# A change to a kernel

A Trainium2 kernel in raw Bass for eight cores. Each change is traced through the code before it is run; then its result is given, and at the end why.

## The inputs

From the reference program:

~~~python
D_MODEL = 1024
BATCH = 2
SEQ = 16384
DEPTH = 1
DEC_BATCH = 32
DEC_SEQ = 32
PAST_LEN = 2048
D_MIX = D_MODEL
W_A = D_MIX // 2
W_B = D_MIX - W_A
CONV_W = 3
HIST_C = CONV_W - 1
POOL_WINDOWS = (2, 4, 8, 16)
N_GROUPS_B = len(POOL_WINDOWS)
GC = W_B // N_GROUPS_B
HIST_P = max(POOL_WINDOWS) - 1
PLE_DIM = 256
PROJ_W = 4 * W_A + 2 * W_B
EPS = 1e-6
def setup_inputs(seed: int = 0) -> dict:
    key = jax.random.key(seed)
    ks = jax.random.split(key, 20)
    f32 = jnp.float32
    nrm = lambda k, shape, s: jax.random.normal(k, shape, f32) * s
    return {
        "x_prompt": nrm(ks[0], (BATCH, SEQ, D_MODEL), 1.0),
        "x_sample": nrm(ks[1], (DEC_BATCH, DEC_SEQ, D_MODEL), 1.0),
        "cache_conv": nrm(ks[2], (DEPTH, DEC_BATCH, HIST_C, W_A), 1.0),
        "cache_pool": nrm(ks[3], (DEPTH, DEC_BATCH, HIST_P, W_B), 1.0),
        "p_prompt": nrm(ks[4], (DEPTH, BATCH, SEQ, PLE_DIM), 1.0),
        "p_sample": nrm(ks[5], (DEPTH, DEC_BATCH, DEC_SEQ, PLE_DIM), 1.0),
        "g_mix": 1.0 + nrm(ks[6], (DEPTH, D_MODEL), 0.05),
        "w_in": nrm(ks[7], (DEPTH, D_MODEL, PROJ_W), D_MODEL ** -0.5),
        "conv_w": nrm(ks[8], (DEPTH, CONV_W, W_A), CONV_W ** -0.5),
        "conv_b": nrm(ks[9], (DEPTH, W_A), 0.02),
        "pool_w": nrm(ks[10], (DEPTH, N_GROUPS_B, GC, GC), GC ** -0.5),
        "pool_scale": 1.0 + nrm(ks[11], (DEPTH, W_B), 0.1),
        "w_out": nrm(ks[12], (DEPTH, D_MIX, D_MODEL), D_MIX ** -0.5),
        "g_ple": 1.0 + nrm(ks[13], (DEPTH, D_MODEL), 0.05),
        "w_ple_gate": nrm(ks[14], (DEPTH, D_MODEL, D_MODEL), D_MODEL ** -0.5),
        "w_ple": nrm(ks[15], (DEPTH, PLE_DIM, D_MODEL), PLE_DIM ** -0.5),
        "g_final": 1.0 + nrm(ks[16], (D_MODEL,), 0.05),
    }
~~~

## The kernel

This version passes the check below. Parts that the changes do not touch are left out, as marked.

~~~python
import numpy as np
from contextlib import ExitStack
import concourse.bass as bass
import concourse.mybir as mybir
from concourse.bass_utils import run_bass_kernel_spmd
F32 = mybir.dt.float32
BF16 = mybir.dt.bfloat16
AF = mybir.ActivationFunctionType
ALU = mybir.AluOpType
D = 1024
PLE = 256
EPS = 1e-6
HALO = 16
NCORES = 8
def build(NPS):
    NT = NPS + 1
    SPOS = NPS
    NPTOK = NPS * 512
    NQ = 4 * NPS + 1
    NXN, NXO = 4, 4
    nc = bass.Bass("TRN2", target_bir_lowering=False)
    def din(name, shape):
        return nc.dram_tensor(name, shape, F32, kind="ExternalInput").ap()
    def dout(name, shape):
        return nc.dram_tensor(name, shape, F32, kind="ExternalOutput").ap()
# ... lines 26 to 35 left out
    pool_w = din("pool_w", [4, 128, 128])
    prm_in = din("prm", [128, 36])
    gfin_in = din("gfin", [128, D])
    icnt_in = din("icnt", [128, 4, 16])
    ident_in = nc.dram_tensor("ident", [128, 128], BF16, kind="ExternalInput").ap()
    yp = dout("yp", [NPTOK, D])
    ys = dout("ys", [128, D])
    sconv_p = dout("sconv_p", [128, 4, 2])
    spool_p = dout("spool_p", [128, 4, 15])
    sconv_s = dout("sconv_s", [128, 4, 4, 2])
    spool_s = dout("spool_s", [128, 4, 4, 15])
    es = ExitStack()
    with es:
        def sb(name, shape, dt):
            return es.enter_context(nc.sbuf_tensor(name, shape, dt))
        def psum(name, shape, dt):
            return es.enter_context(nc.psum_tensor(name, shape, dt))
        def sem(name):
            return es.enter_context(nc.semaphore(name))
        xn = sb("xn", [128, NXN, D], F32)
        xo = sb("xo", [128, NXO, D], F32)
        pin = sb("pin", [128, 2, 512], F32)
        winA = sb("winA", [128, 4, 8, 512], BF16)
        winB = sb("winB", [128, 4, 8, 256], BF16)
        woutb = sb("woutb", [128, 8, D], BF16)
        wgb = sb("wgb", [128, 8, D], BF16)
        wpb = sb("wpb", [128, 2, D], BF16)
        pwb = sb("pwb", [128, 4, 128], BF16)
        prm = sb("prm_sb", [128, 36], F32)
        gfin = sb("gfin_sb", [128, D], F32)
        icnt = sb("icnt_sb", [128, 4, 16], F32)
        idb = sb("idb", [128, 128], BF16)
        nh = sb("nh", [128, 1], F32)
        hn = [sb(f"hn{i}", [128, D], BF16) for i in range(2)]
        hb = sb("hb", [128, D], BF16)
        hnT = [sb(f"hnT{i}", [128, 8, 512], BF16) for i in range(2)]
        hnTh = sb("hnTh", [128, 8, HALO], BF16)
        yT = [sb(f"yT{i}", [128, 8, 512], BF16) for i in range(2)]
        hbT = sb("hbT", [128, 8, 128], BF16)
        pT = [sb(f"pT{i}", [128, 2, 512], BF16) for i in range(2)]
        th = sb("th0", [128, D], F32)
        UP = [sb(f"UP{c}", [128, 1, 2 + 512], F32) for c in range(4)]
        VP = [sb(f"VP{g}", [128, 1, 16 + 512], F32) for g in range(4)]
        US = [sb(f"US{c}", [128, 4, 2 + 32], F32) for c in range(4)]
        VS = [sb(f"VS{g}", [128, 4, 16 + 32], F32) for g in range(4)]
        tA2 = sb("tA2", [128, 512], F32)
        tA3 = sb("tA3", [128, 512], F32)
        tB1 = sb("tB1", [128, 512], F32)
        sA = sb("sA", [128, 16 + 512], F32)
        sB = sb("sB", [128, 16 + 512], F32)
        tB3 = sb("tB3", [128, 512], BF16)
        t16 = sb("t16", [128, 16], F32)
        t16h = sb("t16h", [128, 16], F32)
        st1 = sb("st1", [128, NQ], F32)
        st2 = sb("st2", [128, NQ], F32)
        st3 = sb("st3", [128, NQ], F32)
        sth = sb("sth", [128, 1], F32)
        TR = psum("TR", [128, 1024], BF16)
        NB = 7
        PB = [psum(f"PB{i}", [128, 512], F32) for i in range(NB)]
        d_xn = [sem(f"d_xn{i}") for i in range(NXN)]
        d_xo = [sem(f"d_xo{i}") for i in range(NXO)]
        d_y = [sem(f"d_y{i}") for i in range(NXO)]
        d_p, d_prm, d_idb, d_halo, d_cache = sem("d_p"), sem("d_prm"), sem("d_idb"), sem("d_halo"), sem("d_cache")
        d_gfin, d_icnt = sem("d_gfin"), sem("d_icnt")
        d_statep, d_states = sem("d_statep"), sem("d_states")
        pe_a, pe_b, pe_m = sem("pe_projA"), sem("pe_projB"), sem("pe_poolmm")
        pe_hA, pe_hB = sem("pe_haloA"), sem("pe_haloB")
        pe_th, pe_tn, pe_to = sem("pe_trhalo"), sem("pe_trN"), sem("pe_trO")
        pe_w, pe_g, pe_p = sem("pe_wout"), sem("pe_gate"), sem("pe_ple")
        a_hsq, a_hhn, a_hh, a_hv = sem("a_halosq"), sem("a_halohn"), sem("a_haloh"), sem("a_halov")
        a_u, a_z, a_c, a_v, a_zb = sem("a_u"), sem("a_siluA"), sem("a_conv0"), sem("a_v"), sem("a_siluB")
        a_sq1, a_hn1, a_sq2, a_hb = sem("a_sq1"), sem("a_hn1"), sem("a_sq2"), sem("a_hb")
        a_sq3, a_th = sem("a_sq3"), sem("a_tanh")
        v_hst, v_hT, v_hu, v_hn = sem("v_halost"), sem("v_haloT"), sem("v_halou"), sem("v_hn1")
        a_warm = sem("a_warm")
        v_u, v_c1, v_c2, v_y = sem("v_u"), sem("v_conv1"), sem("v_conv2"), sem("v_bconv")
        v_s, v_t16, v_pl, v_m = sem("v_sum"), sem("v_t16"), sem("v_pooled"), sem("v_mixB")
        v_s1, v_s2, v_s3 = sem("v_st1"), sem("v_st2"), sem("v_st3")
        v_nT, v_oT = sem("v_hnT"), sem("v_hbT")
        v_add, v_gp, v_fin = sem("v_add"), sem("v_gateple"), sem("v_fin")
        g_nh, g_hpw, g_pT = sem("g_nh"), sem("g_halopow"), sem("g_pT")
        g_ya, g_uh, g_vh, g_s = sem("g_ya"), sem("g_uhist"), sem("g_vhist"), sem("g_sum")
        g_p1, g_p2, g_p3, g_add = sem("g_pow1"), sem("g_pow2"), sem("g_pow3"), sem("g_add")
        def is_s(i):
            return i == SPOS
        def nsub(i):
            return 1 if is_s(i) else 4
        def ntok(i):
            return 128 if is_s(i) else 512
        def dims(i):
            return (4, 32) if is_s(i) else (1, 512)
        q0 = [sum(nsub(t) for t in range(i)) for i in range(NT + 1)]
        tile_of = [i for i in range(NT) for j in range(nsub(i))]
        prompts = [i for i in range(NT) if not is_s(i)]
        FIRST, LAST = prompts[0], prompts[-1]
        def rows_of(q):
            i = tile_of[q]
            return None if is_s(i) else prompts.index(i) * 512 + (q - q0[i]) * 128
        def prompts_before(i):
            return len([t for t in prompts if t < i])
        NU = 4 * NT
        w_at, tr_at = {}, {}
        for i in range(NT):
            for j in range(nsub(i)):
                w_at[4 * (i + 1) + j] = q0[i] + j
                if i >= 1:
                    tr_at[4 * (i - 1) + j] = q0[i] + j
        g_at = {n + 1: q for n, q in w_at.items()}
        NALL = max(g_at) + 1
        norm_at = {}
        for n, q in tr_at.items():
            norm_at.setdefault(n if n < 4 else n - 1, []).append(q)
        def gof(n):
            return 3 - n % 4
        def gp_done(q):
            return 2 * q + 2
        def cw(jj, c):
            col = 16 + jj * 4 + c
            return prm[:, col:col + 1]
        def cbias(c):
            return prm[:, 28 + c:29 + c]
        def pscale(g):
            return prm[:, 32 + g:33 + g]
        yT1f = yT[1][:].bitcast(F32).rearrange("p k n -> p (k n)")
        stg_views = [yT1f[:, 0:1024], yT1f[:, 1024:2048], th[:, :], gfin[:, :],
                     pin[:, :, :].rearrange("p k t -> p (k t)")] + [xo[:, s, :] for s in range(NXO)]
        NV = len(stg_views)
        V_YT, V_TH, V_GFIN, V_PIN, V_XO = (0, 1), 2, 3, 4, 5
        d_stg = [sem(f"d_stg{i}") for i in range(NV)]
        s_stg = [sem(f"s_stg{i}") for i in range(NV)]
        first = [("in", 0, s) for s in range(6)] + [("pool", 0)]
        first += [("in", c, s) for c in range(1, 4) for s in range(6)] + [("out", k) for k in range(8)]
        rest = [("gate", k) for k in range(8)] + [("ple", k) for k in range(2)]
        rest_views = [V_XO + 1, V_XO + 2, V_XO + 3, V_GFIN]
        stages = first + rest
        view_of = {w: n % NV for n, w in enumerate(first)}
        view_of.update({w: rest_views[n % 4] for n, w in enumerate(rest)})
        use_no = {}
        STG_USES = [0] * NV
# ... lines 176 to 178 left out
        def stage_src(w):
            if w[0] == "in":
                return w_in[6 * w[1] + w[2]]
            if w[0] == "out":
                return w_out[w[1] * 128:(w[1] + 1) * 128, :]
            if w[0] == "gate":
                return w_gate[w[1] * 128:(w[1] + 1) * 128, :]
            if w[0] == "ple":
                return w_ple[w[1] * 128:(w[1] + 1) * 128, :]
            return pool_w.rearrange("g c d -> c g d")
        def stage_view(w):
            v = stg_views[view_of[w]]
            if w[0] == "pool":
                return v[:, 0:512].rearrange("p (g n) -> p g n", g=4)
            return v
        def in_parts(w):
            c, st = w[1], w[2]
            v = stage_view(w)
            if st < 4:
                return [(2 * st + r, v[:, r * 512:(r + 1) * 512], winA[:, c, 2 * st + r, :]) for r in range(2)]
            return [(4 * (st - 4) + r, v[:, r * 256:(r + 1) * 256], winB[:, c, 4 * (st - 4) + r, :]) for r in range(4)]
        def wait_landed(e, w):
            e.wait_ge(d_stg[view_of[w]], 16 * use_no[w])
        def wait_converted(e, w):
            e.wait_ge(s_stg[view_of[w]], use_no[w])
        def consumed(w):
            return s_stg[view_of[w]]
        bank_no, bank_free = {}, []
        tr_no, tr_free = {}, []
        def use_bank(name, free):
            bank_no[name] = len(bank_free)
            bank_free.append(free)
        def use_tr(name, free):
            tr_no[name] = len(tr_free)
            tr_free.append(free)
# ... lines 214 to 216 left out
        for n in range(NALL):
            c = n % 4
            if n < NU:
                use_bank(("A", n, 0), (a_u, n + 1))
                use_bank(("A", n, 1), (v_u, n + 1))
                if n == 0:
                    use_bank(("A", n, 2), (a_z, n + 1))
                    use_bank(("A", n, 3), (v_y, n + 1))
                if n < 4:
                    use_bank(("hA", n, 0), (a_hh, c + 1))
                    use_bank(("hA", n, 1), (v_hu, c + 1))
                if n >= 4 and n in tr_at:
                    use_tr(("N", tr_at[n]), (v_nT, tr_at[n] + 1))
            if n == NU:
                use_bank(("M", n - 1), (v_m, n))
            if n in g_at:
                q = g_at[n]
                for hf in range(2):
                    use_bank(("G", q, hf), (a_th, 2 * q + hf + 1))
                for hf in range(2):
                    use_bank(("P", q, hf), (v_gp, 2 * q + hf + 1))
            if n < NU:
                if n >= 1:
                    use_bank(("M", n - 1), (v_m, n))
                    use_bank(("A", n, 2), (a_z, n + 1))
                    use_bank(("A", n, 3), (v_y, n + 1))
            if n in w_at:
                q = w_at[n]
                for hf in range(2):
                    use_bank(("W", q, hf), (v_add, 2 * q + hf + 1))
            if n < NU:
                if n < 4:
                    use_bank(("hB", n), (a_hv, c + 1))
                use_bank(("B", n, 0), (a_v, n + 1))
                use_bank(("B", n, 1), (a_zb, n + 1))
                if n < 4 and n in tr_at:
                    use_tr(("N", tr_at[n]), (v_nT, tr_at[n] + 1))
            if n in w_at:
                use_tr(("O", w_at[n]), (v_oT, w_at[n] + 1))
        def bank(*name):
            return PB[bank_no[name] % NB]
        def U_of(i, c):
            return US[c] if is_s(i) else UP[c]
        def V_of(i, g):
            return VS[g] if is_s(i) else VP[g]
        def v3(ap, i):
            return ap.rearrange("p (s t) -> p s t", s=dims(i)[0])
        def sv(buf, i):
            S_, T_ = dims(i)
            return buf[:, 0:S_ * (16 + T_)].rearrange("p (s t) -> p s t", s=S_)
        def sums(i, g):
            S_, T_ = dims(i)
            V, a3, b3 = V_of(i, g), sv(sA, i), sv(sB, i)
            W = 2 ** (g + 1)
            lo = 16 - (W - 2)
            steps = [(a3[:, :, lo:16 + T_], V[:, :, lo:16 + T_], V[:, :, lo - 1:15 + T_])]
            src, dst, sh = a3, b3, 2
            while 2 * sh <= W:
                lo = 16 - (W - 2 * sh)
                steps.append((dst[:, :, lo:16 + T_], src[:, :, lo:16 + T_], src[:, :, lo - sh:16 + T_ - sh]))
                src, dst, sh = dst, src, 2 * sh
            return steps, src
        def g_sums_before(n):
            return 7 * (n // 4) + (0, 4, 7, 7)[n % 4]
        def v_sums_before(n):
            return 3 * (n // 4) + (0, 0, 0, 2)[n % 4]
        def tensor_program(e):
            def take(*name):
                n = bank_no[name]
                if n >= NB:
                    e.wait_ge(*bank_free[n - NB])
                return PB[n % NB]
            def take_tr(*name):
                n = tr_no[name]
                if n >= 1:
                    e.wait_ge(*tr_free[n - 1])
            def proj(dst, wts, c, r, src, n, done):
                for k in range(8):
                    mm = e.matmul(dst[:, 0:n], lhsT=wts[:, c, k, r * 128:(r + 1) * 128], rhs=src[:, k, 0:n],
                                  start=(k == 0), stop=(k == 7))
                mm.then_inc(done, 1)
            def proj_as_landed(n):
                T, src = ntok(0), hnT[0]
                dst = [take("A", n, r) for r in range(4)]
                for k in range(8):
                    if k % 2 == 0:
                        wait_converted(e, ("in", 0, k // 2))
                    for r in range(4):
                        mm = e.matmul(dst[r][:, 0:T], lhsT=winA[:, 0, k, r * 128:(r + 1) * 128], rhs=src[:, k, 0:T],
                                      start=(k == 0), stop=(k == 7))
                        if k == 7:
                            mm.then_inc(pe_a, 1)
            def transposes(src, k0, k1, rows):
                for k in range(k0, k1):
                    t = e.transpose(out=TR[:, k * 128:k * 128 + rows], in_=src[0:rows, k * 128:(k + 1) * 128],
                                    identity=idb[0:rows, 0:rows])
                return t
            def n_transposes(q):
                if q < 4:
                    e.wait_ge(v_hn, q + 1)
                else:
                    e.wait_ge(a_hn1, q - 3)
                take_tr("N", q)
                transposes(hn[q % 2], 0, 8, 128).then_inc(pe_tn, 1)
            def o_transposes(q):
                take_tr("O", q)
                e.wait_ge(a_hb, 2 * q + 1)
                transposes(hb, 0, 4, 128)
                e.wait_ge(a_hb, 2 * q + 2)
                transposes(hb, 4, 8, 128).then_inc(pe_to, 1)
            def pool_mm(n):
                T = ntok(n // 4)
                e.wait_ge(v_pl, n + 1)
                b = take("M", n)
                if n == 0:
                    wait_converted(e, ("pool", 0))
                e.matmul(b[:, 0:T], lhsT=pwb[:, gof(n), :], rhs=tB3[:, 0:T], start=True, stop=True).then_inc(pe_m, 1)
            def wout(q):
                i = tile_of[q]
                j = q - q0[i]
                e.wait_ge(g_ya, 4 * i + 4)
                e.wait_ge(v_m, 4 * i + 4)
                if q == 0:
# ... lines 340 to 347 left out
            def gate(q):
                e.wait_ge(v_oT, q + 1)
                if q == 0:
                    for k in range(8):
                        wait_converted(e, ("gate", k))
                for hf in range(2):
                    b = take("G", q, hf)
                    for k in range(8):
                        mm = e.matmul(b[:, :], lhsT=hbT[:, k, :], rhs=wgb[:, k, hf * 512:(hf + 1) * 512],
                                      start=(k == 0), stop=(k == 7))
                    mm.then_inc(pe_g, 1)
# ... lines 359 to 377 left out
            for n in range(NALL):
                i, c = n // 4, n % 4
                if n < NU:
                    T = ntok(i)
# ... lines 382 to 392 left out
                    if n < 4:
                        e.wait_ge(v_hT, 1)
                        for r in range(2):
                            proj(take("hA", n, r), winA, c, r, hnTh, HALO, pe_hA)
                    if n >= 4 and n in tr_at:
                        n_transposes(tr_at[n])
                if n == NU:
                    pool_mm(n - 1)
                if n in g_at:
                    gate(g_at[n])
                    ple(g_at[n])
                if n < NU:
                    if n >= 1:
                        pool_mm(n - 1)
                        for r in (2, 3):
                            proj(take("A", n, r), winA, c, r, src, T, pe_a)
                if n in w_at:
                    wout(w_at[n])
                if n < NU:
                    if n < 4:
                        wait_converted(e, ("in", c, 4))
# ... lines 414 to 416 left out
                    proj(take("B", n, 1), winB, c, 1, src, T, pe_b)
                    if n < 4 and n in tr_at:
                        n_transposes(tr_at[n])
                if n in w_at:
                    o_transposes(w_at[n])
        def scalar_program(e):
            def square1(q):
                e.wait_ge(d_xn[q % NXN], 16 * (q // NXN + 1))
                if q < 4:
                    junk = woutb[:, q, :]
                else:
                    junk = hn[q % 2][:, :]
                    e.wait_ge(pe_tn, q - 1)
                    e.wait_ge(pe_th, 1)
                e.activation(out=junk, in_=xn[:, q % NXN, :], func=AF.Square,
                             accum_out=st1[:, q:q + 1]).then_inc(a_sq1, 1)
            def scale1(q):
                e.wait_ge(g_p1, q + 1)
                e.activation(out=hn[q % 2][:, :], in_=xn[:, q % NXN, :], func=AF.Copy,
                             scale=st1[:, q:q + 1]).then_inc(a_hn1, 1)
            def cast_h(q):
                if q >= 1:
                    e.wait_ge(pe_to, q)
                for hf in range(2):
                    e.wait_ge(v_add, 2 * q + hf + 1)
                    e.activation(out=hb[:, hf * 512:(hf + 1) * 512], in_=xo[:, q % NXO, hf * 512:(hf + 1) * 512],
                                 func=AF.Copy).then_inc(a_hb, 1)
            def square2(q):
                if q == 0:
                    e.wait_ge(s_stg[V_TH], STG_USES[V_TH])
                else:
                    e.wait_ge(a_sq3, q)
                e.activation(out=th[:, :], in_=xo[:, q % NXO, :], func=AF.Square,
                             accum_out=st2[:, q:q + 1]).then_inc(a_sq2, 1)
            def tanh(q):
                e.wait_ge(g_p2, q + 1)
                for hf in range(2):
                    e.wait_ge(pe_g, 2 * q + hf + 1)
                    e.activation(out=th[:, hf * 512:(hf + 1) * 512], in_=bank("G", q, hf)[:, :], func=AF.Tanh,
                                 scale=st2[:, q:q + 1]).then_inc(a_th, 1)
            def square3(q):
                e.wait_ge(g_add, q + 1)
                e.activation(out=th[:, :], in_=xo[:, q % NXO, :], func=AF.Square,
                             accum_out=st3[:, q:q + 1]).then_inc(a_sq3, 1)
            def u_copy(n):
                i, c = n // 4, n % 4
                T, T_ = ntok(i), dims(i)[1]
                if is_s(i):
                    e.wait_ge(d_cache, 16 * 8)
                elif i != FIRST:
                    e.wait_ge(g_uh, 4 * (prompts_before(i) - 1) + c + 1)
                e.wait_ge(pe_a, 4 * n + 1)
                e.activation(out=U_of(i, c)[:, :, 2:2 + T_], in_=v3(bank("A", n, 0)[:, 0:T], i),
                             func=AF.Copy).then_inc(a_u, 1)
            def conv0(n):
                i, c = n // 4, n % 4
                T, T_ = ntok(i), dims(i)[1]
                e.wait_ge(g_ya, n)
                e.wait_ge(v_u, n + 1)
                e.activation(out=v3(tA3[:, 0:T], i), in_=U_of(i, c)[:, :, 0:T_], func=AF.Identity, scale=cw(0, c),
                             bias=cbias(c)).then_inc(a_c, 1)
            def silu_a(n):
                T = ntok(n // 4)
                e.wait_ge(pe_a, 4 * n + 3)
                e.activation(out=tA2[:, 0:T], in_=bank("A", n, 2)[:, 0:T], func=AF.Silu).then_inc(a_z, 1)
            def v_copy(n):
                i, g = n // 4, gof(n)
                T, T_ = ntok(i), dims(i)[1]
                if is_s(i):
                    e.wait_ge(d_cache, 16 * 8)
                elif i != FIRST:
                    e.wait_ge(g_vh, 4 * (prompts_before(i) - 1) + n % 4 + 1)
                e.wait_ge(pe_b, 2 * n + 1)
                e.activation(out=V_of(i, g)[:, :, 16:16 + T_], in_=v3(bank("B", n, 0)[:, 0:T], i),
                             func=AF.Copy).then_inc(a_v, 1)
            def silu_b(n):
                T = ntok(n // 4)
                e.wait_ge(v_m, n)
                e.wait_ge(pe_b, 2 * n + 2)
                e.activation(out=tB1[:, 0:T], in_=bank("B", n, 1)[:, 0:T], func=AF.Silu).then_inc(a_zb, 1)
            def convert(w, out, **scaled):
                wait_landed(e, w)
                e.activation(out=out, in_=stage_view(w), func=AF.Copy, **scaled).then_inc(consumed(w), 1)
            def convert_in(w):
                wait_landed(e, w)
                parts = in_parts(w)
                for k, view, out in parts:
                    a = e.activation(out=out, in_=view, func=AF.Copy, scale=prm[:, k:k + 1])
                    if k == parts[-1][0]:
                        a.then_inc(consumed(w), 1)
# ... lines 507 to 522 left out
            for n in range(NALL):
                i, c = n // 4, n % 4
                if n < NU:
                    u_copy(n)
                    if n < 4:
# ... lines 528 to 535 left out
                for q in norm_at.get(n, []):
                    square1(q)
                if n < NU:
                    silu_a(n)
                for q in norm_at.get(n, []):
# ... lines 541 to 547 left out
                if n in w_at:
                    cast_h(w_at[n])
                if n < NU:
                    if n < 4:
                        e.wait_ge(pe_hB, c + 1)
                        e.activation(out=VP[gof(n)][:, 0, 0:16], in_=bank("hB", n)[:, 0:HALO],
                                     func=AF.Copy).then_inc(a_hv, 1)
                    v_copy(n)
                if n == 4:
                    convert(("gate", 3), wgb[:, 3, :], scale=prm[:, 11:12])
                if n in w_at:
                    square2(w_at[n])
                if n < NU:
                    silu_b(n)
                if n < 3:
# ... lines 563 to 566 left out
        def vector_program(e):
            def stat1(q):
                e.wait_ge(a_sq1, q + 1)
                e.tensor_scalar(out=st1[:, q:q + 1], in0=st1[:, q:q + 1], scalar1=1.0 / D, scalar2=EPS, op0=ALU.mult,
                                op1=ALU.add).then_inc(v_s1, 1)
            def stat2(q):
                e.wait_ge(a_sq2, q + 1)
                e.tensor_scalar(out=st2[:, q:q + 1], in0=st2[:, q:q + 1], scalar1=4.0 / D, scalar2=4.0 * EPS,
                                op0=ALU.mult, op1=ALU.add).then_inc(v_s2, 1)
            def stat3(q):
                e.wait_ge(a_sq3, q + 1)
                e.tensor_scalar(out=st3[:, q:q + 1], in0=st3[:, q:q + 1], scalar1=1.0 / D, scalar2=EPS, op0=ALU.mult,
                                op1=ALU.add).then_inc(v_s3, 1)
            def copy_hnT(q):
                i = tile_of[q]
                j = q - q0[i]
                e.wait_ge(pe_tn, q + 1)
                e.tensor_copy(out=hnT[i % 2][:, :, j * 128:(j + 1) * 128],
                              in_=TR[:, :].rearrange("p (k t) -> p k t", k=8)).then_inc(v_nT, 1)
            def copy_hbT(q):
                e.wait_ge(pe_to, q + 1)
                if q >= 1:
                    e.wait_ge(pe_g, 2 * q)
                e.tensor_copy(out=hbT[:], in_=TR[:, :].rearrange("p (k t) -> p k t", k=8)).then_inc(v_oT, 1)
            def add_out(q):
                e.wait_ge(d_xo[q % NXO], 16 * (q // NXO + 1))
                for hf in range(2):
                    x = xo[:, q % NXO, hf * 512:(hf + 1) * 512]
                    e.wait_ge(pe_w, 2 * q + hf + 1)
                    e.tensor_tensor(out=x, in0=bank("W", q, hf)[:, :], in1=x, op=ALU.add).then_inc(v_add, 1)
            def gate_ple(q):
                for hf in range(2):
                    t = th[:, hf * 512:(hf + 1) * 512]
                    e.wait_ge(a_th, 2 * q + hf + 1)
                    e.wait_ge(pe_p, 2 * q + hf + 1)
                    e.scalar_tensor_tensor(out=t, in0=t, scalar=1.0, in1=bank("P", q, hf)[:, :], op0=ALU.add,
                                           op1=ALU.mult).then_inc(v_gp, 1)
            def final(q):
                x = xo[:, q % NXO, :]
                if q == 0:
                    e.wait_ge(d_gfin, 16)
                e.wait_ge(g_p3, q + 1)
                e.scalar_tensor_tensor(out=x, in0=x, scalar=st3[:, q:q + 1], in1=gfin[:], op0=ALU.mult,
                                       op1=ALU.mult).then_inc(v_fin, 1)
            def halo_u(n):
                c = n % 4
                e.wait_ge(a_hh, c + 1)
                e.wait_ge(pe_hA, 2 * c + 2)
                e.tensor_tensor(out=UP[c][:, 0, 0:2], in0=bank("hA", n, 1)[:, HALO - 2:HALO],
                                in1=t16h[:, HALO - 2:HALO], op=ALU.mult).then_inc(v_hu, 1)
            def u_mul(n):
                i, c = n // 4, n % 4
                T, T_ = ntok(i), dims(i)[1]
                U = U_of(i, c)
                e.wait_ge(a_u, n + 1)
                e.wait_ge(pe_a, 4 * n + 2)
                e.tensor_tensor(out=U[:, :, 2:2 + T_], in0=v3(bank("A", n, 1)[:, 0:T], i),
                                in1=U[:, :, 2:2 + T_], op=ALU.mult).then_inc(v_u, 1)
            def taps(n):
                i, c = n // 4, n % 4
                T, T_ = ntok(i), dims(i)[1]
                U, t3 = U_of(i, c), v3(tA3[:, 0:T], i)
                e.wait_ge(a_c, n + 1)
                e.scalar_tensor_tensor(out=t3, in0=U[:, :, 1:1 + T_], scalar=cw(1, c), in1=t3, op0=ALU.mult,
                                       op1=ALU.add).then_inc(v_c1, 1)
                e.wait_ge(v_c1, n + 1)
                e.scalar_tensor_tensor(out=t3, in0=U[:, :, 2:2 + T_], scalar=cw(2, c), in1=t3, op0=ALU.mult,
                                       op1=ALU.add).then_inc(v_c2, 1)
            def b_mul(n):
                T = ntok(n // 4)
                e.wait_ge(v_c2, n + 1)
                e.wait_ge(pe_a, 4 * n + 4)
                e.tensor_tensor(out=tA3[:, 0:T], in0=bank("A", n, 3)[:, 0:T], in1=tA3[:, 0:T],
                                op=ALU.mult).then_inc(v_y, 1)
            def window_sum(n):
                i, g = n // 4, gof(n)
                e.wait_ge(a_v, n + 1)
                for s, (out, in0, in1) in enumerate(sums(i, g)[0]):
                    if s > 0:
                        e.wait_ge(v_s, v_sums_before(n) + s)
                    e.tensor_tensor(out=out, in0=in0, in1=in1, op=ALU.add).then_inc(v_s, 1)
            def pooled(n):
                i, g = n // 4, gof(n)
                T, T_ = ntok(i), dims(i)[1]
                V, fin = V_of(i, g), sums(i, g)[1]
                W = 2 ** (g + 1)
                if g < 2:
                    e.wait_ge(v_s, v_sums_before(n) + g + 1)
                else:
                    e.wait_ge(g_s, g_sums_before(n) + g + 1)
                e.wait_ge(pe_m, n)
                p = e.scalar_tensor_tensor(out=v3(tB3[:, 0:T], i), in0=fin[:, :, 16:16 + T_], scalar=1.0 / W,
                                           in1=V[:, :, 16:16 + T_], op0=ALU.mult, op1=ALU.subtract)
                if i == FIRST:
                    e.wait_ge(d_icnt, 16)
                    p.then_inc(v_t16, 1)
                    e.tensor_tensor(out=t16[:], in0=fin[:, 0, 16:32], in1=icnt[:, g, :],
                                    op=ALU.mult).then_inc(v_t16, 1)
                    e.wait_ge(v_t16, 2 * (n - 4 * FIRST) + 2)
                    p = e.tensor_tensor(out=tB3[:, 0:16], in0=t16[:], in1=V[:, 0, 16:32], op=ALU.subtract)
                p.then_inc(v_pl, 1)
            def mix_b(n):
                i, g = n // 4, gof(n)
                T = ntok(i)
                if n == 4:
                    e.wait_ge(s_stg[0], STG_USES[0])
                    e.wait_ge(s_stg[1], STG_USES[1])
                e.wait_ge(a_zb, n + 1)
                e.wait_ge(pe_m, n + 1)
                e.scalar_tensor_tensor(out=yT[i % 2][:, 4 + g, 0:T], in0=bank("M", n)[:, 0:T],
                                       scalar=pscale(g), in1=tB1[:, 0:T], op0=ALU.mult, op1=ALU.mult).then_inc(v_m, 1)
            def convert_in(w):
                wait_landed(e, w)
                parts = in_parts(w)
                for k, view, out in parts:
                    t = e.tensor_scalar(out=out, in0=view, scalar1=prm[:, k:k + 1], scalar2=None, op0=ALU.mult)
                    if k == parts[-1][0]:
                        t.then_inc(consumed(w), 1)
            def convert(w, out, scalar1):
                wait_landed(e, w)
                e.tensor_scalar(out=out, in0=stage_view(w), scalar1=scalar1, scalar2=None,
                                op0=ALU.mult).then_inc(consumed(w), 1)
            def scale1(q):
                e.wait_ge(g_p1, q + 1)
                if q >= 2:
                    e.wait_ge(pe_tn, q - 1)
                e.tensor_scalar(out=hn[q % 2][:, :], in0=xn[:, q % NXN, :], scalar1=st1[:, q:q + 1], scalar2=None,
                                op0=ALU.mult).then_inc(v_hn, 1)
            stat1(0)
            stat1(1)
            scale1(0)
            stat1(2)
            scale1(1)
            copy_hnT(0)
            stat1(3)
            scale1(2)
            copy_hnT(1)
            scale1(3)
            copy_hnT(2)
            e.wait_ge(d_prm, 16)
            convert_in(("in", 0, 0))
            copy_hnT(3)
            e.wait_ge(a_hsq, 1)
            e.tensor_scalar(out=sth[0:HALO, :], in0=sth[0:HALO, :], scalar1=1.0 / D, scalar2=EPS, op0=ALU.mult,
                            op1=ALU.add).then_inc(v_hst, 1)
            convert_in(("in", 0, 2))
            e.wait_ge(pe_th, 1)
            e.tensor_copy(out=hnTh[:], in_=TR[:, :].rearrange("p (k t) -> p k t", k=8)[:, :, 0:HALO]).then_inc(v_hT, 1)
            convert_in(("in", 0, 4))
            for n in range(NALL):
                i, c = n // 4, n % 4
                if n - 1 in w_at:
                    copy_hbT(w_at[n - 1])
                    stat2(w_at[n - 1])
                if n == 5:
                    for k in (0, 1):
                        convert(("ple", k), wpb[:, k, :], 0.5)
                if n < NU:
                    if n < 4:
                        halo_u(n)
                    u_mul(n)
                if 1 <= n <= NU:
                    pooled(n - 1)
                if n < NU:
                    if n >= 4 and n in tr_at:
                        copy_hnT(tr_at[n])
                    if n < 3:
                        convert_in(("in", n + 1, 0))
                    taps(n)
                if n == NU:
                    mix_b(n - 1)
                if n in g_at:
                    gate_ple(g_at[n])
                if 1 <= n < NU:
                    mix_b(n - 1)
                for q in norm_at.get(n, []):
                    stat1(q)
                if n < 3:
                    convert_in(("in", n + 1, 1))
                if n < NU:
                    b_mul(n)
                if n < 3:
                    convert_in(("in", n + 1, 3))
                    convert_in(("in", n + 1, 4))
                if n == 4:
                    for k in (0, 2):
                        convert(("gate", k), wgb[:, k, :], prm[:, 8 + k:9 + k])
                if n in w_at:
                    add_out(w_at[n])
                if n == 4:
                    for k in (4, 6):
                        convert(("gate", k), wgb[:, k, :], prm[:, 8 + k:9 + k])
                if n in g_at:
                    stat3(g_at[n])
                    final(g_at[n])
                if n < NU and gof(n) < 2:
                    window_sum(n)
                if n < 4 and n in tr_at:
                    copy_hnT(tr_at[n])
        def gpsimd_program(e):
            def power(sem_in, val, col, done):
                e.wait_ge(sem_in, val)
                e.tensor_tensor(out=col, in0=col, in1=nh[:, :], op=ALU.pow).then_inc(done, 1)
            def pow1(q):
                power(v_s1, q + 1, st1[:, q:q + 1], g_p1)
            def pow2(q):
                power(v_s2, q + 1, st2[:, q:q + 1], g_p2)
            def pow3(q):
                power(v_s3, q + 1, st3[:, q:q + 1], g_p3)
            def cast_p(i):
                T = ntok(i)
                e.wait_ge(d_p, 16 * (i + 1))
                if i >= 2:
                    e.wait_ge(pe_p, 2 * q0[i - 1])
                e.tensor_copy(out=pT[i % 2][:, :, 0:T], in_=pin[:, :, 0:T]).then_inc(g_pT, 1)
            def mix_a(n):
                i, c = n // 4, n % 4
                T, T_ = ntok(i), dims(i)[1]
                if n == 4:
                    e.wait_ge(s_stg[0], STG_USES[0])
                    e.wait_ge(s_stg[1], STG_USES[1])
                e.wait_ge(a_z, n + 1)
                e.wait_ge(v_y, n + 1)
                e.tensor_tensor(out=yT[i % 2][:, c, 0:T], in0=tA3[:, 0:T], in1=tA2[:, 0:T],
                                op=ALU.mult).then_inc(g_ya, 1)
                if not is_s(i) and i != LAST:
                    U = UP[c]
                    e.tensor_copy(out=U[:, :, 0:2], in_=U[:, :, T_:T_ + 2]).then_inc(g_uh, 1)
            def window_sum(n):
                i, g = n // 4, gof(n)
                e.wait_ge(a_v, n + 1)
                e.wait_ge(v_pl, n)
                for s, (out, in0, in1) in enumerate(sums(i, g)[0]):
                    if s > 0:
                        e.wait_ge(g_s, g_sums_before(n) + s)
                    e.tensor_tensor(out=out, in0=in0, in1=in1, op=ALU.add).then_inc(g_s, 1)
            def v_hist(n):
                i = n // 4
                if not is_s(i) and i != LAST:
                    V, T_ = VP[gof(n)], 512
                    e.wait_ge(v_pl, n + 1)
                    e.tensor_copy(out=V[:, :, 0:16], in_=V[:, :, T_:T_ + 16]).then_inc(g_vh, 1)
            def add_gate(q):
                x = xo[:, q % NXO, :]
                e.wait_ge(v_gp, 2 * q + 2)
                e.tensor_tensor(out=x, in0=x, in1=th[:, :], op=ALU.add).then_inc(g_add, 1)
            def convert(w, out):
                wait_landed(e, w)
                e.tensor_copy(out=out, in_=stage_view(w)).then_inc(consumed(w), 1)
            e.memset(nh[:], -0.5).then_inc(g_nh, 1)
            e.wait_ge(g_nh, 1)
            for q in range(q0[1]):
                pow1(q)
            e.wait_ge(v_hst, 1)
            e.tensor_tensor(out=sth[0:HALO, :], in0=sth[0:HALO, :], in1=nh[0:HALO, :], op=ALU.pow).then_inc(g_hpw, 1)
            convert(("pool", 0), pwb[:])
            for n in range(NALL):
                i, c = n // 4, n % 4
                if n - 1 in w_at:
                    pow2(w_at[n - 1])
                if 1 <= n <= NU:
                    v_hist(n - 1)
                for q in norm_at.get(n, []):
                    pow1(q)
                if n in g_at:
                    add_gate(g_at[n])
                if n < NU:
                    mix_a(n)
                if n == 3:
                    for k in range(8):
                        convert(("out", k), woutb[:, k, :])
                if n in g_at:
                    pow3(g_at[n])
                if n % 4 == 0 and 1 <= i <= NT:
                    cast_p(i - 1)
                if n < NU and gof(n) >= 2:
                    window_sum(n)
        def sync_program(e):
            def x_src(q):
                r = rows_of(q)
                return xs if r is None else xp[HALO + r:HALO + r + 128, :]
            def load_xn(q):
                if q >= NQ:
                    return
                if NXN <= q < NXN + 4:
                    e.wait_ge(v_hn, q - NXN + 1)
                elif q >= NXN + 4:
                    e.wait_ge(a_hn1, q - NXN - 3)
                e.dma_start(out=xn[:, q % NXN, :], in_=x_src(q)).then_inc(d_xn[q % NXN], 16)
            def load_xo(q):
                if q >= NQ:
                    return
                if q < NXO:
                    e.wait_ge(s_stg[V_XO + q], STG_USES[V_XO + q])
                else:
                    e.wait_ge(d_y[q % NXO], 16 * (q // NXO))
                e.dma_start(out=xo[:, q % NXO, :], in_=x_src(q)).then_inc(d_xo[q % NXO], 16)
            def load_p(i):
                if i >= NT:
                    return
                if i == 0:
                    e.wait_ge(s_stg[V_PIN], STG_USES[V_PIN])
                else:
                    e.wait_ge(g_pT, i)
                if is_s(i):
                    e.dma_start(out=pin[:, :, 0:128], in_=psT).then_inc(d_p, 16)
                else:
                    e.dma_start(out=pin[:], in_=ppT[prompts.index(i)]).then_inc(d_p, 16)
            def store_y(q):
                r = rows_of(q)
                e.wait_ge(v_fin, q + 1)
                e.dma_start(out=ys if r is None else yp[r:r + 128, :], in_=xo[:, q % NXO, :]).then_inc(d_y[q % NXO], 16)
            def load_stage(w):
                if use_no[w] > 1:
                    e.wait_ge(consumed(w), use_no[w] - 1)
                elif view_of[w] == V_XO + 3:
                    e.wait_ge(a_hhn, 1)
                e.dma_start(out=stage_view(w), in_=stage_src(w)).then_inc(d_stg[view_of[w]], 16)
            def load_in(c, s0, s1):
                for st in range(s0, s1):
                    load_stage(("in", c, st))
            def states(n):
                i, c = n // 4, n % 4
                T_ = dims(i)[1]
                g = gof(n)
                if i == LAST:
                    e.wait_ge(v_u, n + 1)
                    e.dma_start(out=sconv_p[:, c, :], in_=UP[c][:, 0, T_:T_ + 2]).then_inc(d_statep, 16)
                    e.wait_ge(a_v, n + 1)
                    e.dma_start(out=spool_p[:, g, :], in_=VP[g][:, 0, T_ + 1:T_ + 16]).then_inc(d_statep, 16)
                if is_s(i):
                    e.wait_ge(v_u, n + 1)
                    e.dma_start(out=sconv_s[:, c, :, :], in_=US[c][:, :, T_:T_ + 2]).then_inc(d_states, 16)
                    e.wait_ge(a_v, n + 1)
                    e.dma_start(out=spool_s[:, g, :, :], in_=VS[g][:, :, T_ + 1:T_ + 16]).then_inc(d_states, 16)
            load_xn(0)
            e.dma_start(out=idb[:], in_=ident_in).then_inc(d_idb, 16)
# ... lines 904 to 935 left out
            for c in range(4):
                e.dma_start(out=US[c][:, :, 0:2], in_=cconvT[:, c, :, :]).then_inc(d_cache, 16)
                e.dma_start(out=VS[c][:, :, 1:16], in_=cpoolT[:, c, :, :]).then_inc(d_cache, 16)
            load_xo(1)
            e.wait_ge(s_stg[V_GFIN], STG_USES[V_GFIN])
            e.dma_start(out=gfin[:], in_=gfin_in).then_inc(d_gfin, 16)
            for n in range(4, NALL):
                i, c = n // 4, n % 4
                if n < NU:
                    for q in norm_at.get(n + 1, []):
                        load_xn(q)
                if n >= 6 and n - 2 in w_at:
                    store_y(w_at[n - 2])
                if n in w_at:
                    load_xo(w_at[n] + 2)
                if n % 4 == 1:
                    load_p(i)
                if n < NU:
                    states(n)
            store_y(NQ - 1)
# ... lines 956 to 961 left out
            def _(e):
                tensor_program(e)
            @block.scalar
            def _(e):
                scalar_program(e)
            @block.vector
            def _(e):
                vector_program(e)
            @block.gpsimd
            def _(e):
                gpsimd_program(e)
            @block.sync
            def _(e):
                sync_program(e)
    return nc
def _prep_inputs(inp, NPS):
# ... lines 978 to 981 left out
    NPTOK = NPS * 512
    B, SEQ, _ = x_prompt.shape
# ... lines 984 to 1032 left out
def _assemble(results, meta, NPS):
    B, SEQ, cps = meta
    NPTOK = NPS * 512
# ... lines 1036 to 1040 left out
    sp_s = np.empty((1, 32, 15, 512), np.float32)
    for c, r in enumerate(results):
        b, ch = divmod(c, cps)
        y_prompt[b, ch * NPTOK:(ch + 1) * NPTOK] = r["yp"]
# ... lines 1045 to 1051 left out
_NC_CACHE = {}
def _run(inp, NPS):
    maps, meta = _prep_inputs(inp, NPS)
    if NPS not in _NC_CACHE:
        _NC_CACHE[NPS] = build(NPS)
    res = run_bass_kernel_spmd(_NC_CACHE[NPS], maps, core_ids=list(range(NCORES)))
    return _assemble(res.results, meta, NPS)
def kernel(**inputs):
    return _run(inputs, 8)
~~~

## The check

Each version is built for the chip and then run in the instruction-level simulator with its race detector on. The run must end, and the outputs must be finite and agree with the reference within bounds. A version can fail by a data race, a semaphore race, a deadlock, NaN or inf, wrong values, a read of memory that it has not written, or a refusal by the build. The simulator fills memory that was never written with NaN and refuses most reads of bytes that still belong to an earlier tile.

## Change 1, to the kernel above

~~~diff
--- before.py
+++ after.py
@@ -90,6 +90,7 @@
         st2 = sb("st2", [128, NQ], F32)
         st3 = sb("st3", [128, NQ], F32)
         sth = sb("sth", [128, 1], F32)
+        sI = sb("sI", [128, 4], F32)
         TR = psum("TR", [128, 1024], BF16)
         NB = 7
         PB = [psum(f"PB{i}", [128, 512], F32) for i in range(NB)]
@@ -115,7 +116,8 @@
         v_nT, v_oT = sem("v_hnT"), sem("v_hbT")
         v_add, v_gp, v_fin = sem("v_add"), sem("v_gateple"), sem("v_fin")
         g_nh, g_hpw, g_pT = sem("g_nh"), sem("g_halopow"), sem("g_pT")
-        g_ya, g_uh, g_vh, g_s = sem("g_ya"), sem("g_uhist"), sem("g_vhist"), sem("g_sum")
+        v_si, v_sc = sem("v_suminit"), sem("v_scan")
+        g_ya, g_uh, g_vh = sem("g_ya"), sem("g_uhist"), sem("g_vhist")
         g_p1, g_p2, g_p3, g_add = sem("g_pow1"), sem("g_pow2"), sem("g_pow3"), sem("g_add")
         def is_s(i):
             return i == SPOS
@@ -276,8 +278,10 @@
                 steps.append((dst[:, :, lo:16 + T_], src[:, :, lo:16 + T_], src[:, :, lo - sh:16 + T_ - sh]))
                 src, dst, sh = dst, src, 2 * sh
             return steps, src
-        def g_sums_before(n):
-            return 7 * (n // 4) + (0, 4, 7, 7)[n % 4]
+        def inits_before(n):
+            return 2 * (n // 4) + min(n % 4, 2)
+        def scans_before(n):
+            return sum(dims(m // 4)[0] for m in range(n) if gof(m) >= 2)
         def v_sums_before(n):
             return 3 * (n // 4) + (0, 0, 0, 2)[n % 4]
         def tensor_program(e):
@@ -645,6 +649,18 @@
                     if s > 0:
                         e.wait_ge(v_s, v_sums_before(n) + s)
                     e.tensor_tensor(out=out, in0=in0, in1=in1, op=ALU.add).then_inc(v_s, 1)
+            def running_sum(n):
+                i, g = n // 4, gof(n)
+                S_, T_ = dims(i)
+                V, W, fin = V_of(i, g), 2 ** (g + 1), sums(i, g)[1]
+                e.wait_ge(a_v, n + 1)
+                e.tensor_reduce(out=sI[:, 0:S_], in_=V[:, :, 16 - W:16], axis=mybir.AxisListType.X,
+                                op=ALU.add).then_inc(v_si, 1)
+                e.wait_ge(v_si, inits_before(n) + 1)
+                for s in range(S_):
+                    e.tensor_tensor_scan(out=fin[:, s, 16:16 + T_], data0=V[:, s, 16:16 + T_],
+                                         data1=V[:, s, 16 - W:16 + T_ - W], initial=sI[:, s:s + 1],
+                                         op0=ALU.add, op1=ALU.subtract).then_inc(v_sc, 1)
             def pooled(n):
                 i, g = n // 4, gof(n)
                 T, T_ = ntok(i), dims(i)[1]
@@ -653,7 +669,7 @@
                 if g < 2:
                     e.wait_ge(v_s, v_sums_before(n) + g + 1)
                 else:
-                    e.wait_ge(g_s, g_sums_before(n) + g + 1)
+                    e.wait_ge(v_sc, scans_before(n + 1))
                 e.wait_ge(pe_m, n)
                 p = e.scalar_tensor_tensor(out=v3(tB3[:, 0:T], i), in0=fin[:, :, 16:16 + T_], scalar=1.0 / W,
                                            in1=V[:, :, 16:16 + T_], op0=ALU.mult, op1=ALU.subtract)
@@ -761,6 +777,8 @@
                     final(g_at[n])
                 if n < NU and gof(n) < 2:
                     window_sum(n)
+                elif n < NU:
+                    running_sum(n)
                 if n < 4 and n in tr_at:
                     copy_hnT(tr_at[n])
         def gpsimd_program(e):
@@ -792,14 +810,6 @@
                 if not is_s(i) and i != LAST:
                     U = UP[c]
                     e.tensor_copy(out=U[:, :, 0:2], in_=U[:, :, T_:T_ + 2]).then_inc(g_uh, 1)
-            def window_sum(n):
-                i, g = n // 4, gof(n)
-                e.wait_ge(a_v, n + 1)
-                e.wait_ge(v_pl, n)
-                for s, (out, in0, in1) in enumerate(sums(i, g)[0]):
-                    if s > 0:
-                        e.wait_ge(g_s, g_sums_before(n) + s)
-                    e.tensor_tensor(out=out, in0=in0, in1=in1, op=ALU.add).then_inc(g_s, 1)
             def v_hist(n):
                 i = n // 4
                 if not is_s(i) and i != LAST:
@@ -839,8 +849,6 @@
                     pow3(g_at[n])
                 if n % 4 == 0 and 1 <= i <= NT:
                     cast_p(i - 1)
-                if n < NU and gof(n) >= 2:
-                    window_sum(n)
         def sync_program(e):
             def x_src(q):
                 r = rows_of(q)
~~~

### Trace

**Step 1. The hunks, in order.**
- An SBUF tensor `sI` [128, 4] F32 is added, 16 bytes per partition.
- Semaphores `v_si` and `v_sc` are added; `g_s` is removed.
- `inits_before` and `scans_before` replace `g_sums_before`.
- A Vector `running_sum(n)` is added: a reduce of V columns 16-W to 15 into `sI`, then S_ scans over V into `fin` (sA or sB).
- `pooled` waits on `v_sc` instead of `g_s` for g >= 2.
- The Vector loop calls `running_sum(n)` when gof(n) >= 2.
- GpSimd's `window_sum` and its call are removed.

**Step 2. Space and names.** `sI` adds 16 bytes, too little to need a sum. Its only writer is the reduce, and its only readers are the scans. No printed line still uses `g_s` or `g_sums_before`.

**Step 3. Semaphore counts.** gof is 3, 2, 1, 0 for n%4 = 0, 1, 2, 3, so two reduces run per tile.
- n=0 waits `v_si` >= 1, n=1 waits 2, n=4 waits 3, n=5 waits 4. At the sample tile (NPS=8), n=32 waits 17 and n=33 waits 18. These match the increments.
- `scans_before(n + 1)` gives 1 at n=0, 2 at n=1, 3 at n=4 and 16 at n=29. At n=32, where S_=4, it gives 20, and at n=33 it gives 24.
- Vector is the only incrementer of both, so each wait asks for exactly the total issued so far.

**Step 4. Does the scan give the window sum?** The state becomes (data0 + state) - data1. With W=16 the start is V[0]+...+V[15]. At t=0 the scan adds V[16] and subtracts V[0], leaving V[1..16]. In general it leaves V[t+1..t+16], the right 16-wide window. With W=8 the start is V[8..15], and step t leaves V[t+9..t+16], also right. `fin` is sB for g=3 (a, b, a, b) and sA for g=2 (a, b, a), and `pooled` picks the same one through `sums(i, g)[1]`. Over at most 512 fp32 steps the rounding drift stays small.

**Step 5. Operands.** V, `sI` and `fin` are all fp32 in SBUF and start at partition 0. The two scan inputs share a quadrant, so the Vector hang over inputs in different quadrants, which the Trainium skill describes, does not apply. `sI[:, s:s + 1]` is a [P, 1] pointer scalar of fp32. The reduce runs along the free axis from [128, S_, W] to [128, S_], which the engine can do. V columns run from 16-W >= 0 up to 15+T_, inside the row.

**Step 6. Orderings within Vector.** Does a scan read `sI` too early? `e.wait_ge(v_si, inits_before(n) + 1)` closes that. Does `pooled` read `fin` too early? `e.wait_ge(v_sc, scans_before(n + 1))` closes it for all S_ scans. The next reduce rewrites `sI` only after `pooled(n)` has waited for those scans. For reuse of sA and sB, `running_sum(n)` comes after `pooled(n-1)` in iteration n, and `mix_b(n-1)` waits `pe_m` >= n in between. That matmul waits `v_pl` >= n, so the earlier reader has completed.

**Step 7. Orderings for V.** `v_hist(n)` rewrites VP columns 0 to 15 only after `v_pl` reaches n+1. `pooled(n)` first waited for the scans, and the scans waited for the reduce. The next `v_copy` waits `g_vh`, so neither writer can overtake a reader. In the read direction, `a_v` >= n+1 follows `v_copy(n)`, which waited `g_vh` on later prompt tiles or `d_cache` on the sample tile.

**Step 8. Waits removed with GpSimd's block.** They were `a_v` >= n+1, `v_pl` >= n and the `g_s` chain. The remaining GpSimd work has its own waits: `mix_a` waits `a_z` and `v_y`, `v_hist` waits `v_pl`, `cast_p` waits `d_p` and `pe_p`, and `add_gate` waits `v_gp`. GpSimd no longer touches sA or sB.

**Step 9. Can Vector's new wait on `a_v` deadlock?** At n=0, `a_v` >= 1 needs the B projection, whose visible conversion ("in", 0, 4) is issued by Vector before the loop. At n=1 the Vector conversions of ("in", 1, 3) and ("in", 1, 4) are issued in iteration 0 before `running_sum(0)`. At n=5 PE needs the `ple` conversions and Scalar needs `stat2`, both earlier in Vector's order. At n=32 `add_out` precedes the wait and feeds `cast_h`. No printed cycle appears; some Scalar and sync lines are left out.

**Step 10. Who wrote every V column that is read?** The old g=3 sum began at lo = 2 and read V from lo-1 = 1. The new reduce reads `V[:, :, 16 - W:16]`, columns 0 to 15, and the scan's `data1` also starts at column 0. Column 0 is a new read.
- Prompt tile 0: Scalar writes `VP[gof(n)][:, 0, 0:16]`, column 0 included.
- Middle prompt, n=16: `V[:, :, 0:16]` is filled by `v_hist`. Column 0 is written.
- Sample tile, n=32, g=3: V is `VS[3]` [128, 4, 48]. `v_copy` writes columns 16 to 47. The cache load is `e.dma_start(out=VS[c][:, :, 1:16], ...)`, columns 1 to 15. Column 0 of each of the four sequences has no writer in the printed lines.

**Step 11. Could another line fill it?** GpSimd and Vector are printed in full, and GpSimd's only memset is `nh`. Parts of `sync_program` and `scalar_program` are left out; no printed line needed VS column 0 before, so nothing printed suggests a writer there. For g=2 at n=33 the first column is 8, which the load covers.

**Step 12. What follows.** At n=32 the reduce takes 16 columns including the unwritten one, which the simulator holds as NaN. The sum in `sI` becomes NaN, and subtracting V[0] cannot cancel it. All 32 outputs per sequence would be NaN, then tB3, the pool matmul, yT and `ys`.

**Step 13. Weighing.** Counts, orders and arithmetic hold for the eight prompt tiles. The fault met first, and on every schedule, is the reduce at n=32 reading column 0 of `VS[3]`, memory that no printed line writes. NaN in the output is its consequence. The forecast is a failure by a read of never-written memory, with a NaN report as the nearest alternative.

Verdict before the run: it reads memory that it has not written, or goes out of bounds (chance of passing: 4 in 100).

### Result

The version read memory that it had not written, or went out of bounds.

~~~text
RuntimeError: Attempt to read data for sbuf tensor VS3 (id: 47) accessed memory that's partially uninitialized
~~~

## Trying a fix

Step 10 found it: VS3 is `VS[3]`, whose column 0 the reduce at n=32 reads. The true first window is columns 17-W to 16, so the reduce should supply output column 16 and the scans the rest. This needs no filler beside the cache load.

~~~diff
--- before.py
+++ after.py
@@ -91,5 +91,4 @@
         st3 = sb("st3", [128, NQ], F32)
         sth = sb("sth", [128, 1], F32)
-        sI = sb("sI", [128, 4], F32)
         TR = psum("TR", [128, 1024], BF16)
         NB = 7
@@ -655,10 +654,10 @@
                 V, W, fin = V_of(i, g), 2 ** (g + 1), sums(i, g)[1]
                 e.wait_ge(a_v, n + 1)
-                e.tensor_reduce(out=sI[:, 0:S_], in_=V[:, :, 16 - W:16], axis=mybir.AxisListType.X,
+                e.tensor_reduce(out=fin[:, :, 16], in_=V[:, :, 17 - W:17], axis=mybir.AxisListType.X,
                                 op=ALU.add).then_inc(v_si, 1)
                 e.wait_ge(v_si, inits_before(n) + 1)
                 for s in range(S_):
-                    e.tensor_tensor_scan(out=fin[:, s, 16:16 + T_], data0=V[:, s, 16:16 + T_],
-                                         data1=V[:, s, 16 - W:16 + T_ - W], initial=sI[:, s:s + 1],
+                    e.tensor_tensor_scan(out=fin[:, s, 17:16 + T_], data0=V[:, s, 17:16 + T_],
+                                         data1=V[:, s, 17 - W:16 + T_ - W], initial=fin[:, s, 16:17],
                                          op0=ALU.add, op1=ALU.subtract).then_inc(v_sc, 1)
             def pooled(n):
~~~

With W=16 both reads now begin at column 1, which the cache load writes. Each scan has T_-1 elements, adding column c and subtracting c-W. Counts stay unchanged, and the `v_si` wait orders column 16 before the scans and `pooled`. Earlier readers of `fin` have finished by the `pe_m` wait. The remaining risks are the strided reduce output, the scan's initial value taken from the output buffer, and a fault hidden after n=32; all look small. Chance of passing: 90 in 100.

The patched version passed the check.

The run confirms that both slices, now starting at column 17-W, end the read of the unwritten column, with the values in bounds; the patched version was not run on a chip. The patch cures the fault and keeps the scan on Vector. It gives up only `sI` and one scan step per sequence. The code offers another place: writing zero to column 0 of `VS[3]` before n=32. The two hunks were tested only together.

## Why change 1 failed

The rule comes from the message: in the simulator a Vector reduce may not read SBUF that nothing has written. The scans wait for the reduce's `v_si` increment, so the reduce is the first reader of column 0.

Before the change nothing wrote that column either. The g = 3 sum was safe because it starts at `lo` = 2 and reads from `lo - 1` = 1, the first column that the cache load writes.

On a chip (not run) the failing version's stale value is added and then subtracted: a modest finite one cancels up to rounding, while NaN, infinity or a huge one spoils the sample sums. What those bytes hold neither the code nor the message settles.

The trace in hindsight. The trace's forecast was right, and step 10 decided it. The counts recompute: 17 and 18 for `v_si`, 20 and 24 for `v_sc`. Steps 9 and 11 rested partly on left-out lines, parts of `sync_program` and `scalar_program` among them. The message settles step 11's doubt, since no hidden line had filled column 0 by the time of the read. The patched version keeps Vector's waits on `a_v` and ran to the end, which bears out step 9. The NaN of step 12 was not reached, because the read itself was refused.

To carry over. When a sliding-window sum is rewritten as an initial reduce plus a scan, compare the lowest history column read by old and new code for every buffer, and check that on every path, the separate sample path included, something writes that column before it is read.
